# A change to a kernel

A Trainium2 kernel in raw Bass. Each change is traced through the code before it is run; then its result is given, and at the end why.

## The inputs

From the reference program:

~~~python
D_MODEL = 1024
BATCH = 1
SEQ = 256
DEPTH = 2
DEC_BATCH = 8
DEC_SEQ = 4
PAST_LEN = 2048
PAGE_SIZE = 128
N_A_LAYERS = DEPTH // 2
N_B_LAYERS = DEPTH - N_A_LAYERS
N_DENSE = (DEPTH + 1) // 2
N_MOE = DEPTH // 2
RW_HEAD_DIM = 64
RW_HEADS = D_MODEL // RW_HEAD_DIM
RW_LORA_DECAY = 64
RW_LORA_ICLR = 64
RW_LORA_GATE = 160
RW_GN_EPS = 64e-5
N_HEADS = 16
HEAD_DIM = D_MODEL // N_HEADS
N_KV_HEADS = 4
HEADS_PER_KV = N_HEADS // N_KV_HEADS
N_BRANCH = 3
CMP_BLOCK = 32
CMP_STRIDE = 16
CMP_RATIO = CMP_BLOCK // CMP_STRIDE
CMP_HIDDEN = HEAD_DIM
SLC_BLOCK = 64
SLC_TOP = 16
WINDOW = 512
SLC_QBLOCK = 64
WIN_QBLOCK = 128
ATTN_SCALE = HEAD_DIM ** -0.5
D_FF = 2816
N_EXPERTS = 8
TOP_K = 2
MOE_BLOCK = 128
RMS_EPS = 1e-6
kernel_name = 'rwkv7_yoco_nsa_moe_decode_step'
~~~

The reference program's inputs, by name, type and shape:

~~~text
x_prompt: float32 [1, 256, 1024]
x_sample: float32 [8, 4, 1024]
cache_cmp_kv: float32 [160, 128, 2, 4, 64]
cache_slc_kv: float32 [160, 128, 2, 4, 64]
state_win_kv: float32 [8, 512, 2, 4, 64]
state_wkv: float32 [1, 8, 16, 64, 64]
state_shift: float32 [1, 8, 1024]
page_table: int32 [8, 16]
norm_g: float32 [2, 2, 1024]
rw_mix: float32 [1, 6, 1024]
rw_vec: float32 [1, 7, 1024]
rw_w_rkv: float32 [1, 3, 1024, 1024]
rw_w_o: float32 [1, 1024, 1024]
rw_decay_w1: float32 [1, 1024, 64]
rw_decay_w2: float32 [1, 64, 1024]
rw_iclr_w1: float32 [1, 1024, 64]
rw_iclr_w2: float32 [1, 64, 1024]
rw_gate_w1: float32 [1, 1024, 160]
rw_gate_w2: float32 [1, 160, 1024]
ffn_w_gate: float32 [1, 1024, 2816]
ffn_w_up: float32 [1, 1024, 2816]
ffn_w_down: float32 [1, 2816, 1024]
moe_router: float32 [1, 1024, 8]
moe_w_gate: float32 [1, 8, 1024, 2816]
moe_w_up: float32 [1, 8, 1024, 2816]
moe_w_down: float32 [1, 8, 2816, 1024]
kv_norm_g: float32 [1024]
w_kv: float32 [1024, 1536]
k_norm_g: float32 [3, 64]
cmp_pe: float32 [2, 32, 64]
cmp_w1: float32 [2, 32, 64, 64]
cmp_w2: float32 [2, 64, 64]
w_qg: float32 [1, 1024, 1072]
q_norm_g: float32 [1, 64]
w_o: float32 [1, 1024, 1024]
~~~

## The kernel

This version passes the check below. Parts that the changes do not touch are left out, as marked.

~~~python
import math
from contextlib import ExitStack
import concourse.bass as bass
from concourse import mybir
ALU = mybir.AluOpType
ACT = mybir.ActivationFunctionType
F32 = mybir.dt.float32
I32 = mybir.dt.int32
AX = mybir.AxisListType.X
P = 128
D = 1024
DC = D // P
NP = 256
NB, DS = 8, 4
NS = NB * DS
NT = NP + NS
HD = 64
NH = D // HD
# ... lines 19 to 36 left out
    def __init__(self, eng, sem, value=0):
        self.eng, self.sem, self.value = eng, sem, value
# ... lines 39 to 50 left out
    def sb(self, name, shape, dt=F32, side="left"):
        return self.ctx.enter_context(self.nc.sbuf_tensor(f"{self.name}.{name}", shape, dt, side=side))
    def bank(self, name, shape=(P, 512)):
        return self.ctx.enter_context(self.nc.psum_tensor(f"{self.name}.{name}", list(shape), F32))
    def sem(self, name):
        sem = self.ctx.enter_context(self.nc.semaphore(f"{self.name}.{name}"))
        self.ctx.callback(self.nc.gpsimd.sem_clear, sem)
        return sem
    def block(self):
        return self.ctx.enter_context(self.nc.Block())
def stage_load(nc, G, io):
    with Scope(nc, "load") as s:
        xr = s.sb("x_rows", [P, 3, D])
# ... lines 64 to 133 left out
def stage_norm(nc, G, name, gamma, xn, ahead, work, bank, keep=None):
    with Scope(nc, name) as s:
# ... lines 136 to 143 left out
        def _(act):
# ... lines 145 to 147 left out
            nc.scalar.activation(std, ss, ACT.Sqrt, scale=1.0 / D, bias=G.eps[:, 0:1]).then_inc(rooted, 1)
# ... lines 149 to 162 left out
def stage_rwkv_in(nc, G, R, io, idle):
    with Scope(nc, "rin") as s:
# ... lines 165 to 167 left out
        big = s.sb("w_rkv", [P, 2, DC, D])
        w1 = {"w": s.sb("dw1", [P, DC, 64]), "a": s.sb("aw1", [P, DC, 64]), "g": s.sb("gw1", [P, DC, 160])}
        w2 = {"w": s.sb("dw2", [64, D]), "a": s.sb("aw2", [64, D]), "g": s.sb("gw2", [P, D])}
        g2b = R.v[0:32].rearrange("p c t -> p (c t)")[:, 0:D]
        mid = R.r[:, 0:4, :]
        lastrow = s.sb("shift_cols", [P, DC, 9])
        shrows = idle[0:9].rearrange("p c t -> p (c t)")[:, 0:D]
# ... lines 175 to 189 left out
        done, evac = s.sem("group_done"), s.sem("group_copied")
        cols, shdma, const = s.sem("shift_cols"), s.sem("shift_out"), s.sem("const_step")
        ORDER = ("w", "a", "g", "r", "k", "v")
        READ = {"w": 3, "a": 12, "g": 22, "r": 38, "k": 46, "v": 54}
        MIX = {"r": 0, "w": 1, "k": 2, "v": 3, "a": 4, "g": 5}
        with nc.Block() as block:
# ... lines 196 to 234 left out
            def _(sp):
                sp.wait_ge(done, READ["r"])
# ... lines 237 to 242 left out
            def _(dve):
# ... lines 244 to 254 left out
                for n, name in enumerate(ORDER):
                    if n >= 2:
                        dve.wait_ge(done, READ[ORDER[n - 2]])
# ... lines 258 to 264 left out
            def _(pe):
# ... lines 266 to 271 left out
                def first(n, name, lo, m):
# ... lines 273 to 276 left out
                    last.then_inc(done, 1)
                pe.wait_ge(small_in, 7 * 16)
                pe.wait_ge(cols, 1)
                for half in range(2):
# ... lines 281 to 283 left out
                    last.then_inc(done, 1)
                for n, name in enumerate(("w", "a", "g")):
# ... lines 286 to 292 left out
                    for c in range(DC):
# ... lines 294 to 301 left out
                        last.then_inc(done, 1)
                for n, name in ((3, "r"), (4, "k"), (5, "v")):
                    pe.wait_ge(mixed, n + 1)
                    pe.wait_ge(rkv_in[(n - 3) % 2], 16 * (1 + (n == 5)))
                    for c in range(DC):
# ... lines 307 to 310 left out
                        last.then_inc(done, 1)
            @block.scalar
            def _(act):
                g = [0]
                def group():
                    g[0] += 1
                    act.wait_ge(done, g[0])
# ... lines 318 to 340 left out
def stage_derive(nc, G, R, W):
    with Scope(nc, "der") as s:
        X = s.sb("work", [P, 4, DC, NT])
# ... lines 344 to 347 left out
        rows = X[0:NS].rearrange("p a c t -> p (a c t)")[:, 0:6 * D].rearrange("p (i d) -> p i d", i=6)
# ... lines 349 to 351 left out
        done, evac = s.sem("group_done"), s.sem("group_copied")
        summed, diffd, exp1, exp2, exp3, expd = (s.sem(n) for n in ("cumulated", "cum_before", "exp1", "exp2", "exp3", "decay"))
        scaled = s.sem("scaled")
        W.rows = rows
        NV = NP // CH
        with nc.Block() as block:
            @block.vector
            def _(dve):
# ... lines 360 to 386 left out
                for c in range(DC):
                    dve.wait_ge(done, 2 * c + 1)
                    nc.vector.tensor_tensor(kk[:, c, :], kk[:, c, :], bank[(2 * c + 2) % 8][:, 0:NT], ALU.mult).then_inc(evac, 1)
                    dve.wait_ge(done, 2 * c + 2)
# ... lines 391 to 410 left out
            def _(act):
# ... lines 412 to 423 left out
                for dst in (W.vt, W.bht, W.kht):
                    for p in range(2):
                        for half in range(2):
                            g += 1
                            act.wait_ge(done, g)
                            nc.scalar.copy(dst[:, p, 512 * half:512 * half + 512], bank[(g + 1) % 8][:, :]).then_inc(evac, 1)
                for i in range(6):
                    for half in range(2):
                        g += 1
                        act.wait_ge(done, g)
                        nc.scalar.copy(rows[:, i, 512 * half:512 * half + 512], bank[(g + 1) % 8][0:NS, :]).then_inc(evac, 1)
            @block.tensor
            def _(pe):
# ... lines 437 to 448 left out
                for c in range(DC):
                    for i in (1, 2):
                        if g >= 6:
                            pe.wait_ge(evac, g - 5 if g < 8 else g - 7)
                        nc.tensor.matmul(bank[(g + 2) % 8][:, 0:NT], G.to_head[:, c, :], hs[:, i, :],
                                         start=True, stop=True).then_inc(done, 1)
                        g += 1
                pe.wait_ge(scaled, 1)
                for src in (R.v, x1, x4):
                    for p in range(2):
                        for half in range(2):
                            pe.wait_ge(evac, g - 7)
                            for c in range(4):
                                last = nc.tensor.transpose(bank[(g + 2) % 8][:, P * c:P * c + P],
                                                           src[:, 4 * half + c, P * p:P * p + P], G.ident[:, :])
                            last.then_inc(done, 1)
                            g += 1
                pe.wait_ge(expd, 1)
                for src in (R.r, R.sg, R.k, R.v, kk, b):
                    for half in range(2):
                        pe.wait_ge(evac, g - 7)
                        for c in range(4):
                            last = nc.tensor.transpose(bank[(g + 2) % 8][0:NS, P * c:P * c + P],
                                                       src[:, 4 * half + c, NP:NT], G.ident[:, :])
                        last.then_inc(done, 1)
                        g += 1
SQ = HD // 4
SAMPLE_OPS = 2 * 9 * 2 * DS
PER_LEVEL = 7
def side_uses():
    uses = {}
    def use(*names):
        for name in names:
            uses[name] = len(uses)
    for y in range(2):
        use(("fill", 0, y, 0), ("fill", 0, y, 1))
    use(("abar", 0), ("z", 0))
    for m in range(4):
        if m:
            use(("h1", m - 1, 0), ("h1", m - 1, 1), ("y2", m - 1), ("m1", m - 1, 0), ("m1", m - 1, 1), ("m2", m - 1, 0), ("m2", m - 1, 1))
        if m < 3:
            for y in range(2):
                use(("fill", m + 1, y, 0), ("fill", m + 1, y, 1))
        if m == 2:
            use(("s", 1, 0), ("s", 1, 1))
        if m == 2:
            use(("y", 1, 0), ("y", 1, 1))
        use(("g", m, 0), ("g", m, 1))
        if m < 3:
            use(("abar", m + 1), ("z", m + 1))
    use(("h1", 3, 0), ("h1", 3, 1), ("y2", 3), ("m1", 3, 0), ("m1", 3, 1), ("m2", 3, 0), ("m2", 3, 1))
    for ch in (2, 3):
# ... lines 501 to 507 stand in the diff
        Gt = s.sb("g", [P, 4, 2, 2, HD])
        tt, T, U = s.sb("inv_t", [P, 2, 8, CH]), s.sb("inv", [P, 2, 4, CH]), s.sb("u", [P, 2, 4, CH])
        AZ = s.sb("a_and_z", [P, 8, 2, HD])
        tmp, sav = s.sb("outer", [P, 2, SQ, HD]), s.sb("sa_sample", [P, 2, SQ])
        M, Ss = s.sb("products", [P, 2, 8, 4, CH]), s.sb("state_sample", [P, HD, HD], side="right")
        so = W.kht[0:HD, 0]
        u_bank, t_bank, tt_bank, side = ([s.bank(f"{n}{i}") for i in range(2)] for n in ("u", "t", "tt", "side"))
        uses = side_uses()
        side_mm, side_free = s.sem("side_products"), [s.sem(f"side_free{i}") for i in range(2)]
        first, u_mm, um, t_mm, t_ev, tt_mm, tt_ev = (s.sem(n) for n in (
            "first_level", "u_products", "u_masked", "inv_products", "inv_copied", "inv_t_products", "inv_t_copied"))
        dchain, sampled, s_ready = s.sem("dve_step"), s.sem("sample_ops"), s.sem("state_ready")
        st_mm, st_ev, st_in, st_out = s.sem("state_turned"), s.sem("state_copied"), s.sem("state_in"), W.st_out
        tile = lambda p: slice(P * p, P * p + P)
        chunks = tuple(slice(CH * j, CH * j + CH) for j in range(2))
        state = lambda ch: M2[:, 0] if ch == 1 else Sab[:, ch % 2]
        def side_of(key):
            return side[uses[key] % 2]
        def filled(eng, key):
            eng.wait_ge(side_mm, uses[key] + 1)
        def emptied(eng, key):
            eng.wait_ge(side_free[uses[key] % 2], uses[key] // 2 + 1)
        def reserve(pe, key):
            if uses[key] >= 2:
                pe.wait_ge(side_free[uses[key] % 2], uses[key] // 2)
        def free(ins, key):
            ins.then_inc(side_free[uses[key] % 2], 1)
        with nc.Block() as block:
            @block.tensor
            def _(pe):
                def fill(m, y):
                    for q in range(2):
                        reserve(pe, ("fill", m, y, q))
                    for n, src in enumerate((W.kt, W.bt)):
                        for cc in range(2):
                            for q in range(2):
                                for j in range(2):
                                    f, c = slice(HD * q, HD * q + HD), 4 * (m % 2) + 2 * y + cc
                                    ts = slice(P * (m // 2) + CH * j, P * (m // 2) + CH * j + CH)
                                    at = 256 * cc + P * n
                                    o = side_of(("fill", m, y, q))[chunks[j], at:at + P].rearrange("s (a t) -> s a t", a=2)
                                    last = nc.tensor.matmul(o, src[f, c, ts], W.ar[f, c, :, ts], start=True, stop=True)
                                if n == 1 and cc == 1:
                                    last.then_inc(side_mm, 1)
                def abar(m):
                    key = ("abar", m)
                    reserve(pe, key)
                    for i in range(4):
                        last = nc.tensor.transpose(side_of(key)[:, P * i:P * i + P], W.ar[:, 4 * (m % 2) + i, 0, tile(m // 2)],
# ... lines 557 to 611 left out
                def read_state(m):
                    for j in range(2):
                        reserve(pe, ("h1", m, j))
                    for st in range(2):
                        emptied(pe, ("g", m, st))
                    for c in range(4):
                        for j, r in enumerate(chunks):
                            for q in range(2):
                                o = side_of(("h1", m, j))[HD * q:HD * q + HD, CH * c:CH * c + CH]
                                last = nc.tensor.matmul(o, Gt[r, c, 0, q, :], M[r, m % 2, 2 * c + q, 3, :], start=True, stop=True)
                            if c == 3:
                                last.then_inc(side_mm, 1)
# ... lines 624 to 683 left out
                for m in range(4):
                    for l in range(1, 6):
                        for st in range(2):
                            residue(m, l, st)
                        if m and l == 1:
                            read_state(m - 1)
                            own_output(m - 1)
                        if m and l == 2:
                            state_map(m - 1, 0)
                            state_map(m - 1, 1)
                        if m and l == 3:
                            state_add(m - 1, 0)
                            state_add(m - 1, 1)
                        for st in range(2):
                            deepen(m, l, st)
                        if m < 3 and l in (3, 4):
                            fill(m + 1, l - 3)
                        if m == 2 and l == 4:
                            state_step(1)
                        if m == 2 and l == 5:
                            state_output(1)
                    if m < 3:
                        first_inverse(m + 1, 0)
                    inverse_times(m, 0)
                    if m < 3:
                        first_inverse(m + 1, 1)
                    inverse_times(m, 1)
                    if m < 3:
                        abar(m + 1)
                        z(m + 1)
                read_state(3)
                own_output(3)
                for j in range(2):
                    state_map(3, j)
                for j in range(2):
                    state_add(3, j)
                for ch in (2, 3):
                    state_step(ch)
                    state_output(ch)
                pe.wait_ge(s_ready, 3)
                for c in range(DC):
                    last = nc.tensor.transpose(t_bank[c // 4][0:HD, P * (c % 4):P * (c % 4) + P], state(4)[:, c, :], G.ident[:, :])
                last.then_inc(st_mm, 1)
            @block.vector
            def _(dve):
                step = Chain(dve, dchain)
                four = lambda m: m.unsqueeze(1).to_broadcast([P, 4, CH])
                over_k = lambda i, t: W.sv[:, i, t, :].unsqueeze(1).to_broadcast([P, SQ, HD])
                over_v = lambda ap: ap.unsqueeze(2).to_broadcast([P, SQ, HD])
                op = nc.vector.tensor_tensor
                def sample(n):
                    pair, k, x = n // 18, n % 18 // 2, n % 2
                    t, vs = pair // 2, slice(SQ * (2 * (pair % 2) + x), SQ * (2 * (pair % 2) + x) + SQ)
# ... lines 737 to 743 stand in the diff
                        last = op(o, S, over_k(4, t), ALU.mult)
                    elif k == 1:
                        last = nc.vector.reduce_sum(sav[:, x, :], o, axis=AX)
                    elif k == 2:
                        last = op(S, S, over_k(1, t), ALU.mult)
                    elif k == 3:
                        last = op(o, over_v(sav[:, x, :]), over_k(5, t), ALU.mult)
                    elif k == 4:
                        last = op(S, S, o, ALU.subtract)
                    elif k == 5:
                        last = op(o, over_v(W.sv[:, 3, t, vs]), over_k(2, t), ALU.mult)
                    elif k == 6:
                        last = op(S, S, o, ALU.add)
                    elif k == 7:
                        last = op(o, S, over_k(0, t), ALU.mult)
                    else:
                        last = nc.vector.reduce_sum(W.ys[:, t, vs], o, axis=AX)
                    last.then_inc(sampled, 1)
                def mask_products(m, y):
                    for q in range(2):
                        key = ("fill", m, y, q)
                        filled(dve, key)
                        free(op(M[:, m % 2, 4 * y + q:4 * y + 4:2], side_of(key)[:, :].rearrange("p (i a t) -> p i a t", i=2, a=4),
                                G.mask4[:, :, 0:CH].unsqueeze(1).to_broadcast([P, 2, 4, CH]), ALU.mult), key)
                def start_inverse(m, st):
                    at = M[:, m % 2, 4 * st:4 * st + 4, 2, :]
                    for q in range(2):
                        emptied(dve, ("fill", m, st, q))
                    step(op(at, at, four(G.level[:, 6, 0:CH]), ALU.add))
                    op(tt[:, m % 2, 4 * st:4 * st + 4, :], at, four(G.level[:, 0, 0:CH]), ALU.mult).then_inc(first, 1)
                def mask_residue(m, l, st):
                    dve.wait_ge(u_mm, 10 * m + 2 * (l - 1) + st + 1)
                    op(U[:, st], u_bank[st][:, 0:4 * CH].rearrange("p (h t) -> p h t", h=4), four(G.level[:, l, 0:CH]),
                       ALU.mult).then_inc(um, 1)
                def read_state(m):
                    for j in range(2):
                        key, lo = ("h1", m, j), P * (m // 2) + CH * j
                        filled(dve, key)
                        r = W.ar[:, 4 * (m % 2):4 * (m % 2) + 4, 1, lo:lo + CH]
                        free(op(r, r, side_of(key)[:, 0:4 * CH].rearrange("p (c t) -> p c t", c=4), ALU.add), key)
                def state_step(ch):
                    for m in (2 * (ch // 2), 2 * (ch // 2) + 1):
                        for j in range(2):
                            emptied(dve, ("m2", m, j))
                    if ch > 1:
                        dve.wait_ge(s_ready, ch - 1)
                    step(op(S1[:, :, :], state(ch), W.wc[:, :, ch].unsqueeze(2).to_broadcast([P, DC, HD]), ALU.mult))
                    step(op(S1[:, :, :], S1[:, :, :], M2[:, ch % 2], ALU.add))
                    for q in range(2):
                        key, f = ("s", ch, q), slice(HD * q, HD * q + HD)
                        filled(dve, key)
                        last = op(state(ch + 1)[f], S1[f], side_of(key)[f, :].rearrange("p (c v) -> p c v", c=DC), ALU.add)
                        free(last, key)
                    emptied(dve, ("s", ch, 1))
                    emptied(dve, ("s", ch, 0))
                    dve.sem_inc(s_ready, 1)
                def state_output(ch):
                    rows = slice(CH * (ch % 2), CH * (ch % 2) + CH)
                    for m in (2 * (ch // 2), 2 * (ch // 2) + 1):
                        emptied(dve, ("y2", m))
                    for q in range(2):
                        key = ("y", ch, q)
                        filled(dve, key)
                        y = W.y[rows, ch // 2, :].rearrange("t (c q v) -> t c q v", q=2, v=HD)[:, :, q, :]
                        free(op(y, y, side_of(key)[rows, :].rearrange("t (c v) -> t c v", c=DC), ALU.add), key)
# ... lines 809 to 814 stand in the diff
                            mask_residue(m, l, st)
                        if m and l == 1:
# ... lines 817 to 833 stand in the diff
            @block.scalar
            def _(act):
                def copy_inverse(m, l, st):
                    n = 10 * m + 2 * l + st + 1
                    act.wait_ge(t_mm, n)
                    nc.scalar.copy(T[:, st].rearrange("p h t -> p (h t)"), t_bank[st][:, 0:4 * CH]).then_inc(t_ev, 1)
                def copy_inverse_t(m, l, st):
                    n = 10 * m + 2 * (l - 1) + st + 1
                    act.wait_ge(tt_mm, n)
                    nc.scalar.copy(tt[:, m % 2, 4 * st:4 * st + 4, :].rearrange("p h t -> p (h t)"),
                                   tt_bank[st][:, 0:4 * CH]).then_inc(tt_ev, 1)
                def copy_side(key, dst, src):
                    filled(act, key)
                    free(nc.scalar.copy(dst, src), key)
                def abar_and_z(m):
                    by_head = lambda key: side_of(key)[:, :].rearrange("p (h f) -> p h f", f=HD)
                    copy_side(("abar", m), AZ[:, :, 0, :], by_head(("abar", m)))
# ... lines 851 to 857 stand in the diff
                def own_output(m):
                    key = ("y2", m)
                    copy_side(key, W.y[:, m // 2, 512 * (m % 2):512 * (m % 2) + 512], side_of(key)[:, :])
                def diagonal(key, dst, m, j):
                    filled(act, key)
                    for q in range(2):
                        f = slice(HD * q, HD * q + HD)
                        src = side_of(key)[f, :].rearrange("p (c q v) -> p c q v", c=4, q=2)[:, :, q, :]
                        last = nc.scalar.copy(dst[f, j, 4 * (m % 2):4 * (m % 2) + 4, :], src)
                    free(last, key)
                abar_and_z(0)
                for st in range(2):
                    copy_inverse(0, 0, st)
                for m in range(4):
                    for l in range(1, 6):
                        if m and l == 1:
                            own_output(m - 1)
                        if m and l == 2:
                            for j in range(2):
                                diagonal(("m1", m - 1, j), M1, m - 1, j)
                        if m and l == 3:
                            for j in range(2):
                                diagonal(("m2", m - 1, j), M2, m - 1, j)
                        for st in range(2):
                            if l < 5:
                                copy_inverse(m, l, st)
                            copy_inverse_t(m, l, st)
                    if m < 3:
                        for st in range(2):
                            copy_inverse(m + 1, 0, st)
                    inverse_times(m)
                    if m < 3:
                        abar_and_z(m + 1)
                own_output(3)
                for j in range(2):
                    diagonal(("m1", 3, j), M1, 3, j)
                for j in range(2):
                    diagonal(("m2", 3, j), M2, 3, j)
                act.wait_ge(st_mm, 1)
                for half in range(2):
                    nc.scalar.copy(so[:, 512 * half:512 * half + 512], t_bank[half][0:HD, :]).then_inc(st_ev, 1)
# ... lines 899 to 908 stand in the diff
                sp.wait_ge(sampled, SAMPLE_OPS)
                sp.dma_start(io["wkv_sample"][0].rearrange("b h v k -> (b h) v k"), Ss[:, :, :]).then_inc(st_out, 16)
def stage_rwkv_out(nc, G, R, W, io):
    with Scope(nc, "rout") as s:
        wo = s.sb("wo", [P, DC, D])
        ysq, yq = s.sb("y_sq", [P, 2 * NH + DS, HD]), s.sb("stats", [P, 4, 2 * NH + DS])
        rows, z = s.sb("y_rows", [NS, D]), s.sb("z", [P, DC, NT])
        bank = [s.bank(f"b{i}") for i in range(8)]
        wo_in, dchain, centred, squared = s.sem("wo_in"), s.sem("dve_step"), s.sem("centred"), s.sem("squared")
        var, rooted, normed, spread = s.sem("var"), s.sem("rooted"), s.sem("normed"), s.sem("rows_in")
        turned, zr, mm, ev = s.sem("turned"), s.sem("z_ready"), s.sem("products"), s.sem("added")
        y3 = W.y[:, :, :].rearrange("p a (h d) -> p (a h) d", d=HD)
        n1 = 2 * NH
        with nc.Block() as block:
            @block.sync
            def _(sp):
                sp.dma_start(wo[:, :, :], io["rw_w_o"][0].rearrange("(c p) n -> p c n", p=P)).then_inc(wo_in, 16)
                sp.wait_ge(normed, 1)
                for t in range(DS):
                    sp.dma_start(rows[t:NS:DS, :].rearrange("b (h d) -> b h d", d=HD), W.ys[:, t, :]).then_inc(spread, 16)
                sp.wait_ge(W.st_out, 32)
            @block.vector
            def _(dve):
                step = Chain(dve, dchain)
                nc.vector.reduce_sum(yq[:, 0, 0:n1], y3, axis=AX)
                step(nc.vector.reduce_sum(yq[:, 0, n1:], W.ys[:, :, :], axis=AX))
                step(nc.vector.tensor_scalar(yq[:, 1, :], yq[:, 0, :], 1.0 / HD, None, ALU.mult))
                nc.vector.tensor_tensor(y3, y3, yq[:, 1, 0:n1].unsqueeze(2).to_broadcast([P, n1, HD]), ALU.subtract)
                nc.vector.tensor_tensor(W.ys[:, :, :], W.ys[:, :, :], yq[:, 1, n1:].unsqueeze(2).to_broadcast([P, DS, HD]),
                                        ALU.subtract).then_inc(centred, 1)
                dve.wait_ge(squared, 1)
                nc.vector.reduce_sum(yq[:, 2, :], ysq[:, :, :], axis=AX).then_inc(var, 1)
                dve.wait_ge(rooted, 1)
                step(nc.vector.reciprocal(yq[:, 0, :], yq[:, 3, :]))
                nc.vector.tensor_tensor(y3, y3, yq[:, 0, 0:n1].unsqueeze(2).to_broadcast([P, n1, HD]), ALU.mult)
                nc.vector.tensor_tensor(W.ys[:, :, :], W.ys[:, :, :], yq[:, 0, n1:].unsqueeze(2).to_broadcast([P, DS, HD]),
                                        ALU.mult).then_inc(normed, 1)
                for n in range(5):
                    dve.wait_ge(turned, n + 1)
                    for c in range(4 if n < 4 else DC):
                        cc, p = (4 * (n % 2) + c, n // 2) if n < 4 else (c, 2)
                        w = P if n < 4 else NS
                        last = nc.vector.tensor_scalar(z[:, cc, P * p:P * p + w], bank[n][:, w * c:w * c + w],
                                                       G.pv[:, V_LNW + cc:V_LNW + cc + 1], G.pv[:, V_LNB + cc:V_LNB + cc + 1],
                                                       ALU.mult, ALU.add)
                step(last)
                step(nc.vector.tensor_tensor(z[:, :, :], z[:, :, :], W.bonus[:, :, :], ALU.add))
                nc.vector.tensor_tensor(z[:, :, :], z[:, :, :], R.g[:, :, :], ALU.mult).then_inc(zr, 1)
                for c in range(DC):
                    dve.wait_ge(mm, c + 1)
                    nc.vector.tensor_tensor(G.h[:, c, :], G.h[:, c, :], bank[c % 8][:, 0:NT], ALU.add).then_inc(ev, 1)
            @block.scalar
            def _(act):
                act.wait_ge(centred, 1)
                nc.scalar.activation(ysq[:, 0:n1, :], y3, ACT.Square)
                nc.scalar.activation(ysq[:, n1:, :], W.ys[:, :, :], ACT.Square).then_inc(squared, 1)
# ... lines 965 to 967 left out
            def _(pe):
# ... lines 969 to 974 left out
                pe.wait_ge(spread, 16 * DS)
# ... lines 976 to 992 left out
def stage_ffn(nc, G, io):
    with Scope(nc, "ffn") as s:
# ... lines 995 to 997 left out
        W = s.sb("w", [P, RING, 2 * DC * GW])
# ... lines 999 to 1007 left out
        size = lambda n: 2 * DC * GW if n < NG else count(n - NG) * D
# ... lines 1009 to 1013 left out
        def load(sp, n):
# ... lines 1015 to 1019 left out
            else:
                r = P * ROWS * (n - NG)
                for i in range(2):
                    h = count(n - NG) // 2
                    sp.dma_start(slot.rearrange("p (k n) -> p k n", n=D)[:, h * i:h * i + h],
# ... lines 1025 to 1027 left out
        with nc.Block() as block:
# ... lines 1029 to 1034 left out
            def _(pe):
# ... lines 1036 to 1050 left out
                for j in range(ND):
                    n = NG + j
                    pe.wait_ge(ready, n + 1)
                    hi, lo = (t[:, 0:size(n)].rearrange("p (k n) -> p k n", n=D) for t in (WH[:, n % 2], WL[:, n % 2]))
# ... lines 1055 to 1118 left out
def stage_kv(nc, G, K, io):
    with Scope(nc, "kv") as s:
# ... lines 1121 to 1126 left out
        mm, ev, sqr, ss, root, inv, spread, normed = (s.sem(n) for n in (
            "products", "copied", "squared", "sums", "rooted", "inverted", "spread", "normed"))
# ... lines 1129 to 1138 left out
        with nc.Block() as block:
# ... lines 1140 to 1171 left out
            def _(pe):
# ... lines 1173 to 1187 left out
                for i in range(4):
                    nc.tensor.matmul(bank[i][:, 0:NT], G.to_head[0:8, i, :], hs[:, 1, :], start=True, stop=True).then_inc(spread, 1)
# ... lines 1190 to 1217 left out
            def _(dve):
# ... lines 1219 to 1229 left out
                for i, j in enumerate(ks):
                    dve.wait_ge(spread, i + 1)
# ... lines 1232 to 1494 left out
def stage_query(nc, G, K, Q, io):
    with Scope(nc, "qry") as s:
# ... lines 1497 to 1503 left out
        mm, ev, sqr, ss, root, inv, spread, normed = (s.sem(n) for n in (
            "products", "copied", "squared", "sums", "rooted", "inverted", "spread", "normed"))
# ... lines 1506 to 1508 left out
        def ahead(sp):
            for k in range(DC // 2, DC):
                load_query(sp, io, k, w(k), w_in[1])
            sp.dma_start(wgt[:, :, :], io["w_qg"][0, :, D:D + 48].rearrange("(k p) n -> p k n", p=P)).then_inc(g_in, 16)
        with nc.Block() as block:
# ... lines 1514 to 1517 left out
            def _(pe):
# ... lines 1519 to 1538 left out
                for c in range(DC):
                    if c < 2:
                        pe.wait_ge(ev, DC + 1)
                    nc.tensor.matmul(bank[c][:, 0:NT], G.to_head[:, c, :], hs[:, 1, :], start=True, stop=True).then_inc(spread, 1)
# ... lines 1543 to 1588 left out
            def _(dve):
# ... lines 1590 to 1595 left out
                for c in range(DC):
                    dve.wait_ge(spread, c + 1)
# ... lines 1598 to 1608 left out
def stage_select(nc, G, K, Q, io):
    ROWS = 4 * 4 * DS
    with Scope(nc, "sel") as s:
# ... lines 1612 to 1614 left out
        pt, work, top = s.sb("p_t", [NCMP, 4, P]), s.sb("work", [P, NBLK]), s.sb("top", [P, 8])
        score, chosen = s.sb("score", [P, NBLK]), s.sb("chosen", [P, NBLK - 1])
        bank = [s.bank(f"b{i}") for i in range(8)]
        pstep, dstep, made, spread, sc, nm, ex = (s.sem(n) for n in (
            "pool_step", "dve_step", "made", "spread", "scores", "max_ready", "exps"))
        pn, turned, ptr, imp, cho, rows_mm, pv = (s.sem(n) for n in (
            "p_normed", "turned", "p_t_ready", "importance", "chosen", "mask_rows", "pv"))
        with nc.Block() as block:
# ... lines 1623 to 1645 left out
            def _(pe):
# ... lines 1647 to 1655 left out
                nc.tensor.matmul(bank[3][:, 0:256], tcol[:, :], t4[:, 512:768], start=True, stop=True).then_inc(spread, 1)
# ... lines 1657 to 1686 left out
            def _(dve):
# ... lines 1688 to 1699 left out
                dve.wait_ge(spread, 1)
# ... lines 1701 to 1729 left out
def turn_groups():
    table, done = {}, [0, 0]
    def add(*name, vector):
        done[vector] += 1
        table[name] = (len(table) % 3, vector, done[vector])
# ... lines 1735 to 1744 left out
def w_o_view(K):
    return K.third[:, :].rearrange("p (k n) -> p k n", n=D)
# ... lines 1747 to 1759 left out
        ring, S = [s.bank(f"turned{i}") for i in range(3)], [s.bank(f"scores{i}") for i in range(3)]
# ... lines 1761 to 2027 left out
        sa, sb, turn_bank = ([s.bank(f"{n}{i}") for i in range(2)] for n in ("late", "early", "turned"))
# ... lines 2029 to 2192 left out
def stage_route(nc, G, M, io):
    with Scope(nc, "route") as s:
# ... lines 2195 to 2199 left out
        before = s.sb("before", [P, P])
        some = s.sb("some_more", [1, 1])
        more, acc = s.sb("more_blocks", [1, 2 * NE]), s.sb("blocks_so_far", [1, 2, 2 * NE])
        tok_i, row_i, zero = s.sb("token_numbers", [P, 3], I32), s.sb("token_row", [P, NT], I32), s.sb("zero_row", [1, D])
# ... lines 2204 to 2331 left out
def load_unit(sp, M, io, unit, n):
# ... lines 2333 to 2340 left out
    else:
        for q in range(GW // P):
            sp.dma_start(raw[:, D * q:D * q + D], io["moe_w_down"][0, e, GW * g + P * q:GW * g + P * q + P, :]) \
                .then_inc(arrived, 16)
def stage_moe(nc, G, M, io):
    with Scope(nc, "moe") as s:
# ... lines 2347 to 2349 left out
        wd_hi, wd_lo = (s.sb(n, [P, 2, PAIR, D], F32R) for n in ("w_down_hi", "w_down_lo"))
        xe_hi, xe_lo = s.sb("x_block_hi", [P, 2, DC, P], F32R), s.sb("x_block_lo", [P, 2, DC, P], F32R)
        y = s.sb("y_block", [P, D])
# ... lines 2353 to 2356 left out
        xrow = s.sb("block_rows", [P, D])
# ... lines 2358 to 2361 left out
        gu, silu, hid, turned, ht_high, ht, used, y_ready, spread, added = (s.sem(n) for n in (
            "gate_up", "silu", "hidden", "hidden_turned", "hidden_t_high", "hidden_t_ready", "groups_used", "y_ready",
            "spread", "added"))
        raw_gu = lambda t, x: M.raw[:, units["gu", t, x] % RAW].rearrange("p (k n) -> p k n", n=2 * GW)
        raw_d = lambda t: M.raw[:, units["down", t] % RAW].rearrange("p (q n) -> p q n", n=D)
        def wait_raw(eng, n):
            eng.wait_ge(M.raw_in[n % RAW], 32 * (n // RAW + 1))
        with nc.Block() as block:
# ... lines 2370 to 2388 left out
            def _(pe):
# ... lines 2390 to 2440 left out
                def scatter(e, c):
# ... lines 2442 to 2447 left out
                    nc.tensor.matmul(bank[6 + c % 2][:, 0:NT], y[:, P * c:P * c + P], selt[:, :], start=True, stop=True).then_inc(spread, 1)
# ... lines 2449 to 2473 left out
            def _(act):
# ... lines 2475 to 2496 left out
                def outputs(e):
                    act.wait_ge(used, NG * (e + 1))
                    if e:
                        act.wait_ge(spread, DC * e)
# ... lines 2501 to 2528 left out
            def _(dve):
# ... lines 2530 to 2540 left out
                def sel_t(e):
                    if e:
                        dve.wait_ge(spread, DC * e)
# ... lines 2544 to 2562 left out
                def add(e, c):
                    dve.wait_ge(spread, DC * e + c + 1)
# ... lines 2565 to 2601 left out
def stage_moe_more(nc, G, M, io):
    with Scope(nc, "more") as s:
        RGU, RD, PAIR = 3, 2, GW // P
        wgu, wd = s.sb("w_gate_up", [P, RGU, DC, 2 * GW]), s.sb("w_down", [P, RD, PAIR, D])
        wgu_hi, wgu_lo = (s.sb(n, [P, 2, DC, 2 * GW], F32R) for n in ("w_gate_up_hi", "w_gate_up_lo"))
        wd_hi, wd_lo = (s.sb(n, [P, 2, PAIR, D], F32R) for n in ("w_down_hi", "w_down_lo"))
        xe_hi, xe_lo = s.sb("x_block_hi", [P, DC, P], F32R), s.sb("x_block_lo", [P, DC, P], F32R)
        y = s.sb("y_block", [P, D])
# ... lines 2610 to 2617 left out
        gu, silu, hid, turned, ht_high, ht, used, y_ready, spread, added = (s.sem(n) for n in (
            "gate_up", "silu", "hidden", "hidden_turned", "hidden_t_high", "hidden_t_ready", "groups_used", "y_ready",
            "spread", "added"))
# ... lines 2621 to 2636 left out
        with nc.Block() as block:
# ... lines 2638 to 2658 left out
            def _(pe):
# ... lines 2660 to 2679 left out
                def body(e, blk, n):
# ... lines 2681 to 2710 left out
                    for c in range(DC):
# ... lines 2712 to 2715 left out
                        nc.tensor.matmul(bank[6 + c % 2][:, 0:NT], y[:, P * c:P * c + P], selt[:, :], start=True, stop=True).then_inc(spread, 1)
                pe.sem_inc(used, NG)
                pe.sem_inc(gu, NG)
                for sem in (gathered, sel_turned, turned, spread):
# ... lines 2720 to 2722 left out
            def _(act):
# ... lines 2724 to 2735 left out
                def body(e, blk, n):
# ... lines 2737 to 2752 left out
                    act.wait_ge(spread, 1 + DC * n)
# ... lines 2754 to 2758 left out
            def _(dve):
# ... lines 2760 to 2770 left out
                def body(e, blk, n):
# ... lines 2772 to 2787 left out
                    dve.wait_ge(spread, 1 + DC * n)
# ... lines 2789 to 2801 left out
                    for c in range(DC):
                        dve.wait_ge(spread, 1 + DC * n + c + 1)
# ... lines 2804 to 2809 left out
def stage_store(nc, G, io):
    with Scope(nc, "store") as s:
        rows = s.sb("rows", [P, 3, D])
        bank = [s.bank(f"b{i}") for i in range(6)]
        turned, ev_a, ev_v, out = s.sem("turned"), s.sem("copied_act"), s.sem("copied_dve"), s.sem("y_out")
        with nc.Block() as block:
# ... lines 2816 to 2822 left out
                    last.then_inc(turned, 1)
            def copy(n, f):
                t, m = n // 2, P if n < 4 else NS
                return f(rows[0:m, t, 512 * (n % 2):512 * (n % 2) + 512], bank[n][0:m, :])
            @block.vector
            def _(dve):
                for n in range(0, 6, 2):
                    dve.wait_ge(turned, n + 1)
                    copy(n, nc.vector.tensor_copy).then_inc(ev_v, 1)
            @block.scalar
            def _(act):
                for n in range(1, 6, 2):
                    act.wait_ge(turned, n + 1)
                    copy(n, nc.scalar.copy).then_inc(ev_a, 1)
            @block.sync
            def _(sp):
                for t in range(3):
                    sp.wait_ge(ev_v, t + 1)
                    sp.wait_ge(ev_a, t + 1)
                    if t < 2:
                        sp.dma_start(io["y_prompt"][0, P * t:P * t + P, :], rows[:, t, :]).then_inc(out, 16)
                    else:
                        sp.dma_start(io["y_sample"].rearrange("b t d -> (b t) d"), rows[0:NS, 2, :]).then_inc(out, 16)
                sp.wait_ge(out, 48)
INS = ["x_prompt", "x_sample", "cache_cmp_kv", "cache_slc_kv", "state_win_kv", "state_wkv", "state_shift", "page_table",
       "norm_g", "rw_mix", "rw_vec", "rw_w_rkv", "rw_w_o", "rw_decay_w1", "rw_decay_w2", "rw_iclr_w1", "rw_iclr_w2",
       "rw_gate_w1", "rw_gate_w2", "ffn_w_gate", "ffn_w_up", "ffn_w_down", "moe_router", "moe_w_gate", "moe_w_up",
       "moe_w_down", "kv_norm_g", "w_kv", "k_norm_g", "cmp_pe", "cmp_w1", "cmp_w2", "w_qg", "q_norm_g", "w_o"]
OUTS = [("y_prompt", (1, NP, D)), ("y_sample", (NB, DS, D)),
        ("cmp_kv_prompt", (1, NP, 2, 4, 64)), ("cmp_kv_sample", (NB, DS, 2, 4, 64)),
        ("slc_kv_prompt", (1, NP, 2, 4, 64)), ("slc_kv_sample", (NB, DS, 2, 4, 64)),
        ("win_kv_prompt", (1, NP, 2, 4, 64)), ("win_kv_sample", (NB, 512, 2, 4, 64)),
        ("wkv_prompt", (1, 1, NH, 64, 64)), ("wkv_sample", (1, NB, NH, 64, 64)),
        ("shift_prompt", (1, 1, D)), ("shift_sample", (1, NB, D))]
class Bag:
    pass
def build(nc, io):
    with Scope(nc, "g") as s:
        G = Bag()
        G.h = s.sb("h", [P, DC, NT])
        G.ident, G.ones, G.blk = (s.sb(n, [P, P]) for n in ("ident", "ones", "blk"))
        G.eps, G.gneps = s.sb("eps", [P, 1]), s.sb("gneps", [P, 1])
        G.pv = s.sb("pv", [P, NCOL])
        G.pages, G.pages_in = s.sb("pages", [P, NB], I32), s.sem("pages_in")
        with Scope(nc, "heads") as hd:
            G.head_of, G.to_head = hd.sb("head_of", [P, DC, NH], side="right"), hd.sb("to_head", [NH, DC, P], side="right")
            with Scope(nc, "masks") as s0:
                G.mask4 = s0.sb("mask_products", [P, 4, P], side="right")
                G.level = s0.sb("level", [P, 7, P], side="right")
                stage_load(nc, G, io)
# ... lines 2873 to 2885 stand in the diff
            stage_ffn(nc, G, io)
            with Scope(nc, "nsa") as n:
                K, Q = Bag(), Bag()
                K.win_out = n.sem("win_out")
                K.vn, K.kt = n.sb("v_rows", [P, 3, 2, 2 * P]), n.sb("k_t", [P, 4, NT])
                K.idx, K.rstd = n.sb("cache_rows", [P, NB], I32), n.sb("rstd", [P, NT])
                Q.o, Q.gs = n.sb("o", [P, DC, NT]), n.sb("gate_smp", [P, 3, DC, NS])
                Q.q2 = n.sb("q2", [P, 2 * NB, 32])
                Q.mask_slc, Q.mask_win, Q.mask_new = n.sb("mask_slc", [P, NB, 32]), n.sb("mask_win", [P, 256]), n.sb("mask_new", [P, NB, 32])
                with Scope(nc, "cp") as c:
                    K.kc, K.vc = c.sb("k_cmp", [P, NSEQ, 2, P]), c.sb("v_cmp", [P, NSEQ, 2 * P])
                    K.wq_or_rows, K.wq_in = c.sb("w_q", [P, 3 * 3 * 512]), c.sem("w_q_in")
                    K.wq = K.wq_or_rows[:, 0:DC // 2 * DC * P].rearrange("p (k j n) -> p k j n", k=DC // 2, j=DC)
                    with Scope(nc, "cw") as w:
                        K.w1, K.w2, K.per = w.sb("w1", [P, 2, SUB // 2, 2, HD]), w.sb("w2", [P, 2, P]), w.sb("pe_rows", [2 * SUB, P])
                        K.zeroed, K.cmp_in = w.sem("zeroed"), w.sem("compress_weights_in")
                        K.Z0, K.zc_in, K.kv_out = w.sb("rows", [P, RW]), [w.sem(f"cache_rows_in{i}") for i in range(2)], w.sem("kv_out")
                        stage_kv(nc, G, K, io)
                        stage_compress(nc, G, K, io)
                    Q.q, Q.gates, Q.covers = c.sb("q", [P, DC, NT]), c.sb("gates", [48, NT]), c.sb("covers", [P, NBLK])
                    Q.mask_a, Q.mask_b = c.sb("mask_a", [P, 512]), c.sb("mask_b", [P, 288])
                    Q.gp = c.sb("gate_prm", [P, 3, DC, NP])
                    stage_query(nc, G, K, Q, io)
                    stage_select(nc, G, K, Q, io)
                    K.Z, K.z_in = n.sb("rows_ab", [P, 2, RW], side="right"), [n.sem(f"rows_in{i}") for i in range(3)]
                    stage_prompt(nc, G, K, Q, io)
                K.third, K.wo_in = n.sb("rows_c", [P, RW]), [n.sem(f"w_o_in{i}") for i in range(2)]
                stage_sample(nc, G, K, Q, io)
                stage_attn_out(nc, G, K, Q, io)
        with Scope(nc, "m") as m:
            M = Bag()
            M.xt, M.gate, M.slots = m.sb("x_rows", [P, 3, D]), m.sb("gate", [P, NE, 3]), m.sb("slot_row", [P, P])
            M.slot = m.sb("slot_in_block", [P, TAU * NE, 3])
            M.tok_gate, M.token_row = m.sb("token_and_gate", [P, NE, 3, 2]), m.sb("token_row", [P, NT])
            M.rows = nc.dram_tensor("normed_rows", [NT + 1, D], F32).ap()
            M.more, M.order = m.sb("runs", [1, 2 * NE + 1], I32), m.sb("blocks_before", [1, 2 * NE], I32)
            with Scope(nc, "mw") as w:
                M.raw, M.raw_in = w.sb("raw", [P, RAW, HALF * 2 * GW]), [w.sem(f"raw_in{i}") for i in range(RAW)]
                stage_route(nc, G, M, io)
                stage_moe(nc, G, M, io)
            stage_moe_more(nc, G, M, io)
        stage_store(nc, G, io)
def kernel(**inputs):
    import numpy as _np
    import concourse.bacc as _bacc
    from concourse.bass_utils import run_bass_kernel_spmd as _run
    nc = _bacc.Bacc("TRN2", target_bir_lowering=False, num_devices=1)
    arrays, io = {}, {}
    for name in INS:
        a = _np.ascontiguousarray(inputs[name])
# ... lines 2936 to 2942 left out
~~~

## The check

Each version is built for the chip and then run in the instruction-level simulator with its race detector on. The run must end, and the outputs must be finite and agree with the reference within bounds. A version can fail by a data race, a semaphore race, a deadlock, NaN or inf, wrong values, a read of memory that it has not written, or a refusal by the build. The simulator fills memory that was never written with NaN and refuses most reads of bytes that still belong to an earlier tile. The race detector takes semaphore waits and drains, with what follows from them, as order. Queue order serves between TensorE's matmuls and transposes, except in the row-tile case below; on another engine it does not order a compute instruction's write after an earlier compute instruction's read, whatever the distance. It also counts as data races, when nothing orders them, two engines on one PSUM bank and 32-partition quadrant, reads included; two matmuls from different row tiles of one tiling mode into one bank and quadrant; and two Pool instructions in which different Q7 cores both read or both write the same 16 partitions, the cores being counted from each operand's start partition. A wait on an engine's compute instruction covers its earlier compute instructions. Most reads of SBUF or PSUM bytes last written under another tensor's name are refused, padding included.

## Change 1, to the kernel above

~~~diff
--- before.py
+++ after.py
@@ -501,7 +501,7 @@
         use(("s", ch, 0), ("s", ch, 1), ("y", ch, 0), ("y", ch, 1))
     return uses
 def stage_wkv(nc, G, R, W, io, outer):
-    W.y, W.ys = outer.sb("y", [P, 2, D]), outer.sb("y_sample", [P, DS, HD])
+    W.y = outer.sb("y", [P, 2, D])
     with Scope(nc, "wkv") as s:
         M1, M2 = s.sb("m1", [P, 2, DC, HD]), s.sb("m2", [P, 2, DC, HD])
         Sab, S1 = s.sb("state", [P, 2, DC, HD]), s.sb("state_decayed", [P, DC, HD])
@@ -737,7 +737,8 @@
                     S, o = Ss[:, vs, :], tmp[:, x]
                     if n == 0:
                         dve.wait_ge(st_in, 16)
-                        dve.wait_ge(W.spread, 16 * 6 * DS)
+                    if n % (2 * 2 * 9) == 0:
+                        dve.wait_ge(W.spread[t], 16 * 6)
                     if n >= 2:
                         dve.wait_ge(sampled, n - 1)
                     if k == 0:
@@ -809,6 +810,7 @@
                 for st in range(2):
                     mask_products(0, st)
                     start_inverse(0, st)
+                done = 0
                 for m in range(4):
                     for l in range(1, 6):
                         for st in range(2):
@@ -817,17 +819,18 @@
                             read_state(m - 1)
                         if m < 3 and l in (4, 5):
                             start_inverse(m + 1, l - 4)
-                        for n in range(PER_LEVEL):
-                            sample(PER_LEVEL * (5 * m + l - 1) + n)
+                        for n in range(PER_LEVEL if m < 3 else PER_LEVEL - 1):
+                            sample(done)
+                            done += 1
                         if m < 3 and l in (3, 4):
                             mask_products(m + 1, l - 3)
                         if m == 2 and l == 4:
                             state_step(1)
                         if m == 2 and l == 5:
                             state_output(1)
-                for n in range(20 * PER_LEVEL, SAMPLE_OPS):
+                read_state(3)
+                for n in range(done, SAMPLE_OPS):
                     sample(n)
-                read_state(3)
                 for ch in (2, 3):
                     state_step(ch)
                     state_output(ch)
@@ -851,7 +854,8 @@
                     copy_side(("z", m), AZ[:, :, 1, :], by_head(("z", m)))
                 def inverse_times(m):
                     if m == 0:
-                        act.wait_ge(W.spread, 16 * 6 * DS)
+                        for t in range(DS):
+                            act.wait_ge(W.spread[t], 16 * 6)
                     for st in range(2):
                         key = ("g", m, st)
                         copy_side(key, Gt[:, 2 * st:2 * st + 2].rearrange("p c k q f -> p (c k q f)"), side_of(key)[:, :])
@@ -899,10 +903,10 @@
             @block.sync
             def _(sp):
                 sp.dma_start(Ss[:, :, :], io["state_wkv"][0].rearrange("b h v k -> (b h) v k")).then_inc(st_in, 16)
-                for i in range(6):
-                    for t in range(DS):
+                for t in range(DS):
+                    for i in range(6):
                         sp.dma_start(W.sv[:, i, t, :], W.rows[t:NS:DS, i, :].rearrange("b (h d) -> b h d", d=HD)) \
-                            .then_inc(W.spread, 16)
+                            .then_inc(W.spread[t], 16)
                 sp.wait_ge(st_ev, 2)
                 sp.dma_start(io["wkv_prompt"][0, 0].rearrange("h v k -> v h k"),
                              so.rearrange("v (h k) -> v h k", k=HD)).then_inc(st_out, 16)
@@ -2873,13 +2877,14 @@
                 with Scope(nc, "rw") as r:
                     R, W = Bag(), Bag()
                     R.g, W.bonus = r.sb("g", [P, DC, NT]), r.sb("bonus", [P, DC, NT])
-                    W.spread, W.st_out = r.sem("samples_spread"), r.sem("state_out")
+                    W.spread, W.st_out = [r.sem(f"samples_spread{t}") for t in range(DS)], r.sem("state_out")
                     with Scope(nc, "ri") as ri:
                         R.r, R.k, R.v, R.sg, R.a = (ri.sb(n, [P, DC, NT], side="right") for n in ("r", "k", "v", "sg", "a"))
                         stage_rwkv_in(nc, G, R, io, W.bonus)
                         W.ar, W.bt, W.kt = r.sb("ar", [P, DC, 2, NP]), r.sb("bt", [P, DC, NP]), r.sb("kt", [P, DC, NP])
                         W.vt, W.bht, W.kht = (r.sb(n, [P, 2, D]) for n in ("vt", "bht", "kht"))
                         W.wc, W.sv = r.sb("wc", [P, DC, NP // CH]), r.sb("sv", [P, 6, DS, HD])
+                        W.ys = r.sb("y_sample", [P, DS, HD])
                         stage_derive(nc, G, R, W)
                     stage_wkv(nc, G, R, W, io, r)
                     stage_rwkv_out(nc, G, R, W, io)
~~~

### Trace

1. The diff in order.
 - `W.ys` (P × 4 × 64 fp32, 1024 B) leaves `stage_wkv`; only `W.y` (8192 B) is allocated there.
 - `sample(n)`: the single wait on `W.spread` for 384 becomes, whenever `n % 36 == 0`, a wait on `W.spread[t]` for 96.
 - DVE main loop: a counter `done`, 7 samples per level for m = 0..2 and 6 for m = 3; `read_state(3)` moves ahead of the trailing samples.
 - ACT `inverse_times(0)` waits on all four `W.spread[t]`.
 - The sync queue swaps the loops to t outer, i inner, and increments `W.spread[t]`.
 - `build`: four semaphores replace one; `W.ys` is allocated after `W.sv` and before `stage_derive`.

2. `W.ys` placement. Does anything use it before it exists, or read it unwritten? It is now made before both stages. The k = 8 branch writes `W.ys[:, t, vs]`. With SQ = 16, `pair % 2` in 0..1 and x in 0..1 give vs starts 0, 16, 32, 48, so for each t all 64 columns are written. The next reader is `reduce_sum(yq[:, 0, n1:], W.ys...)` in `stage_rwkv_out`, under the same tensor. Closed by the eight pairs covering t = 0..3.

3. Space. The extra 1024 B now live through `stage_derive`. Printed left buffers there: h 9216, three squares 1536, eps, gneps and pages 40, g and bonus 18432, ar 16384, bt and kt 16384, three row buffers 24576, wc 128, sv 6144, ys 1024, work 36864: 130728 B. Right: five R buffers 46080, head_of 512, to_head 4096, mask4 2048, level 3584: 56320 B. Together 187048 B against about 212992 usable (the Trainium skill, "SBUF — State Buffer": about 208 KiB after the descriptor scratch). Lines 344 to 347 may hold more, and `NCOL` is not printed. Even two further [P, DC, NT] buffers (18432) and a three-row `hs` (3456) give 208936, leaving about 4 KB for `pv`. The full total cannot be formed, but nothing printed exceeds the limit. The wkv-time sum is unchanged.

4. Layout over `W.rows`. `rows` is the first 6·1024·4 = 24576 B of `der.work`, still being read by the spread DMAs inside wkv after that scope ended. Which wkv buffers land on it? With base B = start of `der.work`, the left allocations are: y B+0..8 KiB, M1 8..12, M2 12..16, Sab 16..20, S1 20..22, Gt 22..26, tt 26..30, T 30..32, U 32..34, AZ 34..38, tmp 38..46, then sav and M. `rows` ends at B+24. Overlapping: y, M1, M2, Sab, S1 and the front of Gt. Before, ys sat at 8..9 and tt began at 27; now tt begins at 26, still above 24. ys now sits below B, outside the rows.

5. Early writes by DVE. `start_inverse(0, st)` writes tt at 26..30 and M (left, after sav) with no spread wait: outside the rows. U at 32..34 is outside too. Samples of t = 0 write tmp, sav, `Ss` (right) and ys after only `W.spread[0]`. Can one overwrite rows of t = 1..3 still being read? All four lie outside B..B+24, so no. Had ys stayed at 8..9 this would have been a hazard; its move closes it.

6. Early writes by ACT. `abar_and_z(0)` writes AZ at 34..38, `copy_inverse(0, ...)` T at 30..32, `copy_inverse_t` tt at 26..30. The first overlapping write is Gt in `inverse_times(0)`, behind `for t in range(DS): act.wait_ge(W.spread[t], 16 * 6)`. Later M1, M2 and y writes by ACT follow in its program after that wait.

7. DVE writes to S1, Sab and y. Formerly DVE itself had waited for all 24 DMAs at n = 0. At m = 2, l = 4, `done` after its samples is 7·14 = 98, so DVE has waited for t = 0, 1, 2 only (n = 0, 36, 72); t = 3 comes at n = 108. `state_step(1)` then writes S1 at 20..22 and Sab. Is that unordered against the t = 3 DMAs reading rows? It starts with `emptied(dve, ("m2", m, j))` for m = 0, 1. Those frees come from ACT's `diagonal(("m2", m - 1, j), M2, ...)`, which runs at m = 1 and m = 2, l = 3, after ACT's four waits in `inverse_times(0)`. The order is DMA completion, ACT wait, ACT copy, increment, DVE wait. `state_output(1)` is later in DVE order and also waits on `y2`, freed by ACT. Closed.

8. Semaphore counts. For each t there are six DMAs × 16 = 96, exactly the awaited total, so no partial completion can satisfy it. The Trainium skill ("DMA: Bandwidth & Descriptors") warns that shared semaphores mislead on intermediate counts; here the only target is the full one. No other t increments the same semaphore, and it is never reused. Three more semaphores in `r` sit beside 16 or so in wkv, against the 256 on the core, of which some are reserved; other stages' counts are left out but those scopes are not nested in `r`, apart from derive, rin (with the norm inside it) and rout.

9. Data for sample ops. n = 36t gives pair = 2t, k = 0, x = 0, t = pair // 2. Checks: n = 36 → pair 2, t = 1; n = 72 → t = 2; n = 108 → pair 6, t = 3. The first read of `W.sv[:, 4, t]` is at that op, and n = 36t + 1 follows on the same engine after its wait. n = 35 has pair 1, t = 0. The six i slices are all behind the 96. Correct.

10. Sample schedule. m = 0..2: 15·7 = 105; m = 3: 5·6 = 30, so done = 135. The tail runs 135..143, nine ops; total 144 = SAMPLE_OPS, each n once and in order. The wait `sampled >= n - 1` proves ops 0..n−2 complete: op n depends on op n−2 of the same x, and op n−1 works on the other x half. At a pair change, n writes `tmp[:, x]` last read by n−2. When t advances, the S slices return from much earlier pairs. `sp.wait_ge(sampled, SAMPLE_OPS)` is still met.

11. `read_state(3)` before the tail. Could it deadlock? It waits for the `h1` fills of m = 3; PE's `read_state` needs side slots and ACT's frees of `("g", 3, st)`. All DVE `mask_residue` calls for m = 3, both st at l = 5 included, precede it. No sample increment is awaited by PE or ACT in printed lines; PE lines 557 to 611 and 624 to 683 are left out but unchanged. The tail samples touch neither W.ar nor side banks. `state_step(2)` afterwards keeps its own `emptied` and `s_ready` waits, and its first write of S1 is behind `emptied(("s", 1, q))` from the previous step. Doing the read earlier frees the slots earlier.

12. Deadlock through the new waits. The sync queue issues the state load and 24 spread DMAs with no wait before them, so every `W.spread[t]` is reached regardless of DVE or ACT. Destination slices of `W.sv` are disjoint in (i, t). No cycle.

13. Fewer samples at m = 3. Did a removed `sampled` wait order another DVE pair? Six per level remain, there is no `mask_products` or `start_inverse` at m = 3, and `mask_residue` writes U behind `u_mm`. Nothing is lost.

14. Weighing. No fault follows from the traced lines. The riskiest new access is `state_step(1)` writing S1 and Sab over rows that the t = 3 DMAs read, since DVE has not waited for t = 3; it closes through ACT's four-way wait and `emptied(dve, ("m2", m, j))`. Second is the early ys write, closed by allocating it below `der.work`. Residual doubt is the 1 KiB in derive and the unprinted lines. The forecast is a pass.

Verdict before the run: it passes the check (chance of passing: 91 in 100).

### Result

The version passed the check. It also gave the right result on a Trainium2 chip.

## Why change 1 passed

A near version failed with a data race:

~~~text
RaceCondition: Single-core race (core 0)
WRITE(rw.y_sample) without proper synchronization with prior op READ(der.work) that updates rw.samples_spread1 to 48, but this WRITE only waited on rw.samples_spread1 >= 0. The prior op is SDMA packets on HWDGE queue of SP (qSPDynamicHW) engines 0,1,2,3,4,5,6,7 (#31 on engine 0).
Prior Instruction I-3975 :  SP DMACopy out=[dt.float32@rw.sv_set+576:[[1536, 128], [1, 1], [1, 64]]] in=[dt.float32@der.work_set+11264:[[36864, 8], [64, 16], [1, 64]]] queue=qSPDynamicHW mode=Copy oob_is_err=True cce_op=AluOpType.bypass single_packet=False ant_dge_precooked=False  update:S[rw.samples_spread1]+=16
[cut]
~~~

From that version to this one:

~~~diff
--- before.py
+++ after.py
@@ -502,5 +502,5 @@
     return uses
 def stage_wkv(nc, G, R, W, io, outer):
-    W.y, W.ys = outer.sb("y", [P, 2, D]), outer.sb("y_sample", [P, DS, HD])
+    W.y = outer.sb("y", [P, 2, D])
     with Scope(nc, "wkv") as s:
         M1, M2 = s.sb("m1", [P, 2, DC, HD]), s.sb("m2", [P, 2, DC, HD])
@@ -2885,4 +2885,5 @@
                         W.vt, W.bht, W.kht = (r.sb(n, [P, 2, D]) for n in ("vt", "bht", "kht"))
                         W.wc, W.sv = r.sb("wc", [P, DC, NP // CH]), r.sb("sv", [P, 6, DS, HD])
+                        W.ys = r.sb("y_sample", [P, DS, HD])
                         stage_derive(nc, G, R, W)
                     stage_wkv(nc, G, R, W, io, r)
~~~

The easiest place to break was the first write of `W.ys`. DVE now starts the t = 0 samples after `dve.wait_ge(W.spread[t], 16 * 6)` covers only t = 0, while the DMAs for t = 1..3 may still read `W.rows`, the front of `der.work`.

`W.ys = r.sb("y_sample", [P, DS, HD])`, placed before `stage_derive`, gives it bytes below `der.work`. The near version allocated it in `stage_wkv` after `y` (8192 B), so it took bytes 8192 to 9215 of the freed work buffer. Rows `i` = 2 lie at bytes 8192 to 12287.

The message fits: `rw.sv_set+576` is 9 × 64, so `i` = 2, t = 1. `der.work_set+11264` is 9216 + 2048, partition 1 and `i` = 2. Being the third DMA of t = 1, it raises `samples_spread1` to 48. The write to `rw.y_sample` waited for 0. It is likely the t = 0 `reduce_sum(W.ys[:, t, vs], o, axis=AX)`, since the message does not name the writer.

The deciding rule, from the message, is that an engine's write over bytes a DMA still reads must be ordered after that DMA's completion, for example by the engine's own wait or through another engine's wait and a later increment. The kernel before the change waited for all 24 DMAs (384) at `n == 0`, which protected the old placement.

The remaining overlaps (`Gt`, `M1`, `M2`, `Sab`, `S1`, `y`) stay behind ACT's four waits and the `emptied` chain.

The trace in hindsight. The forecast was right. Step 5 decided it: "Had ys stayed at 8..9 this would have been a hazard", which is exactly the near version's race. Steps 6 and 7 close the other buffers over the rows. Step 7's count holds: 14 levels of 7 give 98, so DVE has waited for t = 0, 1 and 2, and ACT's four waits cover t = 3. Step 14 ranked that access above the ys write, although the ys write is the one a run shows failing, when its allocation is left in `stage_wkv`. Step 3 rested on lines left out of `stage_derive` and on `NCOL`; the pass settles that the extra 1024 B fit. Step 11 rested partly on left-out TensorE lines; the pass settles that no deadlock arises.

To carry over. When one wait for a whole group of DMAs is split into waits per part, check every buffer written after the first partial wait for overlap with the freed source that the remaining DMAs still read, including small buffers allocated in an outer scope.
